# A change to a kernel

A Trainium2 kernel in Tile. Each change is traced through the code before it is run; then its result is given, and at the end why.

## The inputs

From the reference program:

~~~python
D_MODEL = 1024
BATCH = 1
SEQ = 128
DEPTH = 2
DEC_BATCH = 1
DEC_SEQ = 256
PAST_LEN = 128
GRID_W = 64
N_DIR = 2
D_MIX = D_MODEL
GROUP_W = D_MIX // 4
HEAD_DIM = 64
N_HEADS_G = GROUP_W // HEAD_DIM
D_FF = 4 * D_MODEL
MOD_CH = 6
NORM_EPS = 1e-6
LB_FLOOR = 1e-30
RW_LORA_W = 16
RW_LORA_A = 16
RW_LORA_G = 32
RW_GN_EPS = 64e-5
RW_COLS = 3 * GROUP_W + N_DIR * RW_LORA_W + N_DIR * RW_LORA_A + RW_LORA_G
RW_SPLITS = [GROUP_W, 2 * GROUP_W, 3 * GROUP_W, 3 * GROUP_W + N_DIR * RW_LORA_W,
             3 * GROUP_W + N_DIR * RW_LORA_W + N_DIR * RW_LORA_A]
HG_CHUNK = 16
HG_COLS = 5 * GROUP_W
SSD_GROUPS = 2
SSD_STATE = 128
SSD_CHUNK = 64
SS_CONV_CH = GROUP_W + 2 * SSD_GROUPS * SSD_STATE
SS_COLS = GROUP_W + SS_CONV_CH + N_DIR * N_HEADS_G
LRU_C = 8.0
LR_COLS = 2 * GROUP_W
CONV_W = 4
CONV_PAD_L = 2
CONV_PAD_R = 1
P_IN = RW_COLS + HG_COLS + SS_COLS + LR_COLS
kernel_name = 'hybrid_bidir_recurrent_diffusion_step'
_first_inputs = setup_inputs
~~~

The reference program's inputs, by name, type and shape:

~~~text
x_prompt: float32 [1, 128, 1024]
x_sample: float32 [1, 256, 1024]
state_rwkv: float32 [1, 2, 2, 4, 64, 64]
state_hgrn: float32 [1, 2, 2, 4, 64, 64]
state_ssd: float32 [1, 2, 2, 4, 64, 128]
state_lru: float32 [1, 2, 2, 256]
c: float32 [1, 1024]
c_ctx: float32 [1024]
mod_w: float32 [2, 1024, 6144]
mod_b: float32 [2, 6144]
norm_g: float32 [2, 4, 1024]
w_in: float32 [2, 1024, 3688]
w_out: float32 [2, 1024, 1024]
rw_mu: float32 [2, 864]
rw_w0: float32 [2, 2, 256]
rw_w2: float32 [2, 2, 16, 256]
rw_a0: float32 [2, 2, 256]
rw_a2: float32 [2, 2, 16, 256]
rw_g2: float32 [2, 32, 256]
rw_kk: float32 [2, 256]
rw_ka: float32 [2, 256]
rw_rk: float32 [2, 4, 64]
rw_ln_w: float32 [2, 256]
rw_ln_b: float32 [2, 256]
hg_lb: float32 [2, 2, 256]
hg_norm: float32 [2, 256]
ss_conv_w: float32 [2, 4, 768]
ss_conv_b: float32 [2, 768]
ss_dt_bias: float32 [2, 2, 4]
ss_A_log: float32 [2, 2, 4]
ss_D: float32 [2, 4]
ss_norm: float32 [2, 256]
lr_conv_w: float32 [2, 4, 256]
lr_conv_b: float32 [2, 256]
lr_wa: float32 [2, 2, 4, 64, 64]
lr_ba: float32 [2, 2, 256]
lr_wx: float32 [2, 2, 4, 64, 64]
lr_bx: float32 [2, 2, 256]
lr_lam: float32 [2, 2, 256]
mlp_w1: float32 [2, 1024, 4096]
mlp_w2: float32 [2, 4096, 1024]
~~~

## The kernel

This version passes the check below. Parts that the changes do not touch are left out, as marked.

~~~python
import math
from contextlib import ExitStack, contextmanager
import numpy as np
import concourse.bass as bass
import concourse.tile as tile
from concourse import mybir
from concourse._compat import with_exitstack
F32 = mybir.dt.float32
F32R = mybir.dt.float32r
I32 = mybir.dt.int32
AF = mybir.ActivationFunctionType
OP = mybir.AluOpType
AX = mybir.AxisListType
PSUM = bass.MemoryType.PSUM
L = 2
D = 1024
NCTX, NLAT, NT = 128, 256, 384
KT = D // 128
NFF = 32
EPS = 1e-6
GN_EPS = 64e-5
DECAY = math.exp(-0.5)
GELU_C = math.sqrt(2.0 / math.pi)
GAP = 386
NSTASH, HELD = 7, 3
RIGHT = ("hgrn", "ssd", "lru")
ROUND, URGENT, MODS, PSTEP, FIRST = 3000, 24, 0.4, 4, 4
ORD = 9
NAMES = ("sh1", "sc1", "g1", "sh2", "sc2", "g2")
EARLY, BESIDE = (((0, 2, 512), (0, 4, 256)), ()), (((1, 2, 512),), ())
SUMS = ((1, 0), (1, 1), (0, 5), (1, 4)), ((1, 5),)
FRESH = 2
CONV = tuple(range(17, 23)) + (25, 26)
TOK = (0, 130, 258)
LEVELS = (1, 2, 4, 8, 16, 32)
RW0, HG0, SS0, LR0 = 0, 864, 2144, 3176
def _tile_columns():
    r = lambda a, n=128: list(range(a, a + n))
    t = [r(RW0 + 768, 96) + r(SS0 + 1024, 8)]
    t += [r(RW0 + 256), r(RW0 + 384), r(RW0), r(RW0 + 128), r(RW0 + 512), r(RW0 + 640)]
    for p in range(2):
        for part in (2, 3, 0, 1, 4):
            t.append(r(HG0 + part * 256 + p * 128))
    t += [r(SS0 + 256 + 128 * i) for i in range(6)] + [r(SS0 + 128 * i) for i in range(2)]
    t += [r(LR0 + 256 + 128 * i) for i in range(2)] + [r(LR0 + 128 * i) for i in range(2)]
    return t
COLS = _tile_columns()
NTILE = len(COLS)
GROUPS = ("rwkv", "hgrn", "ssd", "lru")
T_HG, T_SS, T_LR = 7, 17, 25
_r = sum((list(range(*{"hgrn": (T_HG, T_SS), "ssd": (T_SS, T_LR), "lru": (T_LR, NTILE)}[k])) for k in RIGHT), [])
ORDER = [0, 1, 3, 5] + _r[:ORD] + [2, 4, 6] + _r[ORD:]
def _constants():
    p = np.arange(128)[:, None]
    j = np.arange(128)[None, :]
    hp, s = p // 64, p % 64
    hj, t = j // 64, j % 64
    same = hp == hj
    c = {}
    c["ident"] = p == j
    c["stack"] = s == np.arange(64)[None, :]
    c["bd"] = same
    c["ones"] = np.ones((128, 128))
    c["le"] = p <= j
    c["ge"] = p >= j
    t = np.arange(64)[None, :]
    c["fm"] = np.concatenate([s < t, s <= t], axis=1)
    c["bm"] = np.concatenate([s > t, s >= t], axis=1)
    up, down = (s % 2 == 0) & (t == s + 1), (s % 2 == 1) & (t == s - 1)
    c["f1"], c["b1"] = -1.0 * np.concatenate([down, up], axis=1), -1.0 * np.concatenate([up, down], axis=1)
    for h in LEVELS:
        block = s // (2 * h) == t // (2 * h)
        if h > 1:
            c[f"wf{h}"] = block & ((s // h) % 2 == 1) & ((t // h) % 2 == 0)
            c[f"wb{h}"] = block & ((s // h) % 2 == 0) & ((t // h) % 2 == 1)
        c[f"a{h}"] = block & (s // h != t // h)
    q = np.arange(128)[:, None]
    c["pick"] = (p % 32 == np.arange(16)[None, :]) & (p < 64)
    c["mix"] = np.concatenate([q < 88, q < 48, q < 8], axis=1)
    return {k: np.asarray(v, np.float32) for k, v in c.items()}
CONST = _constants()
COFF = {}
# ... lines 83 to 86 left out
NCONST = _o
POFF = {}
_o = 0
for _k, _n in (("mu", 7), ("w0", 4), ("a0", 4), ("kk", 2), ("ka", 2), ("rk", 2), ("lnw", 2), ("lnb", 2),
               ("hgn", 2), ("ssn", 2), ("scw", 24), ("scb", 6), ("lcw", 8), ("lcb", 2), ("g1", 8), ("g2", 8),
               ("ba", 4), ("bx", 4), ("lam", 4), ("lb", 4), ("alog", 8), ("dtb", 8), ("dd", 256)):
    POFF[_k] = (_o, _n)
    _o += _n
NPAR = _o
def layout(i):
# ... lines 97 to 126 left out
    def put(nm, v):
        off, n = POFF[nm]
        par[:, :, off:off + n] = v
# ... lines 130 to 137 left out
    for nm, src in (("w0", "rw_w0"), ("a0", "rw_a0"), ("kk", "rw_kk"), ("ka", "rw_ka"), ("rk", "rw_rk"),
                    ("lnw", "rw_ln_w"), ("lnb", "rw_ln_b"), ("hgn", "hg_norm"), ("ssn", "ss_norm"),
                    ("scb", "ss_conv_b"), ("lcb", "lr_conv_b"), ("ba", "lr_ba"), ("bx", "lr_bx"),
                    ("lam", "lr_lam"), ("lb", "hg_lb")):
        put(nm, ch(a[src]))
# ... lines 143 to 156 left out
OUTS = {"yp": (NCTX, D), "ys": (NLAT, D), "n_rw": (128, L, 2, 2, 64), "n_hg": (128, L, 2, 2, 64),
        "n_ss": (128, L, 2, 256), "n_lr": (128, L, 2, 2)}
def returned(r):
    rw = r["n_rw"].reshape(2, 64, L, 2, 2, 64).transpose(2, 3, 4, 0, 5, 1).reshape(1, L, 2, 4, 64, 64)
    hg = r["n_hg"].reshape(2, 64, L, 2, 2, 64).transpose(2, 3, 4, 0, 1, 5).reshape(1, L, 2, 4, 64, 64)
    ss = r["n_ss"].transpose(1, 2, 3, 0).reshape(1, L, 2, 4, 64, 128)
    lr = r["n_lr"].transpose(1, 2, 3, 0).reshape(1, L, 2, 256)
    return (r["yp"].reshape(1, NCTX, D), r["ys"].reshape(1, NLAT, D),
            *(np.ascontiguousarray(v) for v in (rw, hg, ss, lr)))
def finished(flow):
    try:
        while True:
            next(flow)
    except StopIteration as e:
        return e.value
class Tensor:
    def __init__(self, tc):
        self.tc, self.engine, self.last = tc, tc.nc.tensor, None
        self.ordered, self.ns = False, 0.0
    def put(self, ins, left, right):
        size = lambda v: math.prod(v.shape[1:])
# ... lines 178 to 185 left out
        if self.ordered:
            if self.last is not None:
                self.tc.add_manual_dep(ins.ins, self.last.name, mybir.DependencyInfo(
# ... lines 189 to 191 left out
    def matmul(self, out, left, right, **k):
        return self.put(self.engine.matmul(out, left, right, **k), left, right)
    def transpose(self, out, left, right):
        return self.put(self.engine.transpose(out, left, right), left, right)
class Trunk:
    def __init__(self, ctx, tc, a, o):
        self.ctx, self.tc, self.nc, self.a, self.o = ctx, tc, tc.nc, a, o
        nc = tc.nc
        self.T, self.V, self.S, self.G = Tensor(tc), nc.vector, nc.scalar, nc.gpsimd
        pool = lambda name, **k: ctx.enter_context(tc.tile_pool(name=name, **k))
        self.keep = pool("keep", bufs=1)
        self.lay = pool("lay", bufs=1)
        self.wts = pool("wts", bufs=2)
# ... lines 205 to 207 left out
        self.ps = pool("ps", bufs=2, space=PSUM)
        self.n = 0
    def name(self, s):
        self.n += 1
        return f"{s}_{self.n}"
    BANKS = {"pj": 2, "md": 1, "r0": 1, "r1": 1, "r2": 1, "h": 2}
    def bank(self, tag=None):
        if tag is None:
            tag = self.ring[0]
            self.ring.append(self.ring.pop(0))
        return self.ps.tile([128, 512], F32, tag=tag, bufs=self.BANKS[tag], name=self.name(tag))
    def small(self, n, tag, dt=F32, bufs=None):
        k = {} if bufs is None else {"bufs": bufs}
        return self.tiny.tile([128, n], dt, tag=tag, name=self.name(tag), **k)
    def c(self, nm):
        o, n = COFF[nm]
        return self.cst[:, o:o + n]
    def p(self, nm, i=None, n=1):
        o, w = POFF[nm]
        if i is None:
            return self.par[self.l][:, o:o + w]
        return self.par[self.l][:, o + i:o + i + n]
    def rsqrt(self, m, n, tag):
        V = self.V
        b = self.small(n, tag + "b", I32)
        y = self.small(n, tag + "y")
        mh = self.small(n, tag + "m")
        t = self.small(n, tag + "t")
        V.tensor_scalar(b, m.bitcast(I32), 1, None, op0=OP.logical_shift_right)
        V.tensor_scalar(y.bitcast(I32), b, -1.0, float(0x5F3759DF), op0=OP.mult, op1=OP.add)
# ... lines 238 to 246 left out
    def start(self):
        nc, a = self.nc, self.a
        self.cst = self.keep.tile([128, NCONST], F32, name="cst")
        nc.sync.dma_start(self.c("ident"), a["cst"][:, 0:128])
        self.par = [self.keep.tile([128, NPAR], F32, name=f"par{l}") for l in range(L)]
        self.csil = self.keep.tile([128, KT, 32], F32, name="csil")
        cond = self.lay.tile([128, KT, 32], F32, tag="row", name="cond")
        nc.sync.dma_start(cond, a["cond"])
        self.home = [a["xp"], a["xs"][0:128], a["xs"][128:256]]
        sg = self.lay.tile([128, KT, 32], F32, tag="mb", name="condsg")
# ... lines 257 to 259 left out
        self.unit1 = self.keep.tile([128, 64], F32, name="unit1")
        self.G.memset(self.unit1, 0.0)
        self.G.memset(self.unit1[:, 31:32], 1.0)
        self.pick = self.keep.tile([128, 16], F32R, name="pick")
        h = self.begin()
        self.reset = self.keep.tile([128, NT], F32, name="reset")
# ... lines 266 to 268 left out
    def begin(self):
        nc, a, V, T = self.nc, self.a, self.V, self.T
        h = self.split_buffers()
        scale, sh = (self.lay.tile([128, KT, 2], F32, tag=t, name=self.name(t)) for t in ("scale", "sh"))
        W, nk = D // 2, KT // 2
        with self.tc.tile_pool(name="first", bufs=1) as pool, self.tc.tile_pool(name=self.name("np"), bufs=2) as self.np:
            ws, mbs, xs = [], [], []
            for f in range(2):
                for k in range(KT):
                    w = pool.tile([128, 2, W], F32, tag=f"w{f}_{k}", name=self.name("w"))
# ... lines 279 to 284 left out
                    if f == 0 and k % 2 and k < 7:
                        t = k // 2
                        x = pool.tile([128, D], F32, tag=f"x{t}", name=self.name("x"))
                        nc.sync.dma_start(x, self.home[t])
                        xs.append(x)
                    if k == 5:
                        mb = self.np.tile([64, W], F32, tag="mb", name=self.name("mb"))
# ... lines 292 to 299 left out
            for f in range(2):
# ... lines 301 to 305 left out
                row = self.np.tile([64, W], F32, tag="row", name=self.name("row"))
# ... lines 307 to 319 left out
    def state(self, nm, sh):
        t = self.mp.tile([128] + sh, F32, tag=nm, name=self.name(nm))
        self.nc.sync.dma_start(t, self.a[nm][:, self.l])
        return t
    def unit(self, src, pool=None, bufs=2):
        raw = self.wts.tile([128, 1024], F32, tag="raw", name=self.name("raw"), bufs=2)
        self.nc.sync.dma_start(raw, src)
        return self.split_tile(pool or self.wts, "w", raw, 1024, bufs)
    def prepare(self, srcs):
        self.fresh = [self.unit(src, self.ahead, FRESH) for src in srcs]
    def rows_steps(self, w, h, last=None):
        ps = self.bank("pj")
# ... lines 332 to 344 left out
    def rows_by_tokens(self, w, h, last):
        return finished(self.rows_steps(w, h, last))
    def projection(self, l, n, h):
        early = l and n in ORDER[:FRESH]
        w = self.fresh.pop(0) if early else self.unit(self.a["win"][l, n])
        ps = yield from self.rows_steps(w, h, 2 if early else None)
        t = self.stash.tile([128, GAP + 3], F32, tag="st", name=self.name("st"), bufs=NSTASH)
# ... lines 352 to 361 left out
    def tokens_by_cols(self, acc, w, x, t, first, last):
        (whi, wlo), (xh, xl) = w, x
        s = slice(t * 128, t * 128 + 128)
        for a, ww, st, sp in ((xh, whi, first, False), (xh, wlo, False, False), (xl, whi, False, last)):
            for n in range(2):
                self.T.matmul(acc[n], a[:, s], ww[:, n * 512:n * 512 + 512], start=st, stop=sp)
    def accumulate(self, acc, parts, first, held=0, pool=None, along=iter(())):
# ... lines 369 to 375 left out
        def finish(t):
            for i, (w, x) in enumerate(kept):
                self.tokens_by_cols(acc[t], w, x, t, first and i + n == 0, i == held - 1)
            return acc[t]
        return finish
    def modulation(self, l, v, W, hold, pool, bufs):
        ps = self.bank("md")[:, :W]
        mb = self.modulation_bias(l, v, W, self.lay)
        for k in range(KT):
            w = []
            for q in range(W // 256):
                tag, dt = ("mw", F32) if pool is not self.ahead else (("wh", "wl")[(k + q) % 2], F32R)
                w.append(pool.tile([128, 1024], dt, tag=tag, name=self.name("mw"), bufs=bufs).bitcast(F32))
# ... lines 389 to 397 left out
    def modulation_sums(self, l, v, hold, pool, bufs=3):
        V, T, W = self.V, self.T, 256
        mb = self.modulation_bias(l, v, W, pool)
        acc = pool.tile([128, 2, 1024], F32, tag="ma", name=self.name("ma"), bufs=2)
        for k in range(KT):
            w = pool.tile([128, 1024], F32, tag="ms", name=self.name("ms"), bufs=bufs)
# ... lines 404 to 412 left out
        ps = self.bank("pj")[:, :W]
# ... lines 414 to 418 left out
    def modulation_bias(self, l, v, W, pool):
        mb = pool.tile([128, 512], F32, tag="mb", name=self.name("mb"))[:, :W]
        src = self.a["mod_b"][l]
        self.nc.sync.dma_start(mb, bass.AP(tensor=src.tensor, offset=src.offset + 1024 * v, ap=[[W, 4], [0, 32], [1, W]]))
        return mb
    def modulated(self, l, v, W, hold, ps, mb, pool):
        nc, a = self.nc, self.a
        row = pool.tile([128, 512], F32, tag="row", name=self.name("row"))[:, :W]
        self.V.tensor_add(row, ps, mb)
        n = 1024 // W
        for q in range(W // 256):
            nm, j, t = NAMES[v + q], q * n, row
            r = slice(32 * j, 32 * (j + n))
            if nm[:2] != "sh":
                t = pool.tile([128, 512], F32, tag="mb", name=self.name("gp"))[:, :W]
# ... lines 434 to 439 left out
    def inverse_rms(self, halves):
        acc = self.small(2, "nacc", bufs=6)
        for i, v in enumerate(halves):
            junk = self.np.tile([128, 512], F32, tag="junk", name=self.name("junk"), bufs=1)
            self.S.activation(junk, v, AF.Square, scale=1.0 / 32, accum_out=acc[:, i:i + 1])
        V = self.V
# ... lines 446 to 450 left out
        V.scalar_tensor_tensor(t, y, mh, y, op0=OP.mult, op1=OP.mult)
        V.scalar_tensor_tensor(y, t, 1.5, y, op0=OP.add, op1=OP.mult)
        return y
    def split_buffers(self):
        return tuple(self.hp.tile([128, KT, NT], F32R, tag=t, name=self.name(t)) for t in ("hhi", "hlo"))
    def turn_over(self, x, banks):
        r = self.inverse_rms([x[:, 512 * n:512 * n + 512] for n in range(2)])
        diag = self.np.tile([128, 128], F32, tag="diag", name=self.name("diag"))
        self.V.tensor_scalar(diag, self.c("ident"), r, None, op0=OP.mult)
        for k in range(KT):
            c = slice(k % 4 * 128, k % 4 * 128 + 128)
            self.T.matmul(banks[k // 4][:, c], x[:, k * 128:k * 128 + 128], diag, start=True, stop=True)
    def modulate(self, t, ks, banks, hhi, hlo, scale, sh):
        j = 0 if t == 0 else 1
        s = slice(t * 128, t * 128 + 128)
        h = self.np.tile([128, ks.stop - ks.start, 128], F32, tag="h", name=self.name("h"), bufs=3)
        for k in range(ks.start, ks.stop):
            pt = banks[k // 4][:, k % 4 * 128:k % 4 * 128 + 128]
            self.S.activation(hhi[:, k, s], pt, AF.Identity, bias=sh[:, k, j:j + 1], scale=scale[:, k, j:j + 1])
            self.V.tensor_scalar(h[:, k - ks.start, :], pt, scale[:, k, j:j + 1], sh[:, k, j:j + 1], op0=OP.mult, op1=OP.add)
        self.V.tensor_sub(hlo[:, ks, s], h, hhi[:, ks, s].bitcast(F32))
    def prenorm(self, x, t, pt, hhi, hlo, scale, sh):
# ... lines 473 to 478 left out
        for q in range(2):
            xs.append(self.np.tile([128, 512], F32, tag=f"xs{q}", name=self.name("xs"), bufs=1))
            (self.G if q else self.V).tensor_mul(xs[q], halves[q], scale[:, j, 512 * q:512 * q + 512])
        r = self.inverse_rms(halves)
        diag = self.np.tile([128, 128], F32, tag="diag", name=self.name("diag"))
        self.V.tensor_scalar(diag, self.c("ident"), r, None, op0=OP.mult)
# ... lines 485 to 493 left out
    def postnorm(self, x, acc, gate, t):
        j = 0 if t == 0 else 1
        ys = []
        for n in range(2):
            y = self.np.tile([128, 512], F32, tag="pn", name=self.name("pn"), bufs=3)
            self.V.tensor_mul(y, acc[n], gate[:, j, 512 * n:512 * n + 512])
            ys.append(y)
        r = self.inverse_rms(acc)
        for n in range(2):
            v = x[:, 512 * n:512 * n + 512]
            self.V.scalar_tensor_tensor(v, ys[n], r, v, op0=OP.mult, op1=OP.add)
    def acc_banks(self, tags):
        return [[self.bank(b) for b in bs] for bs in tags]
    def split_tile(self, pool, tag, v, n, bufs=1):
        hi = pool.tile([128, n], F32R, tag=tag + "h", name=self.name(tag + "h"), bufs=bufs)
        lo = pool.tile([128, n], F32R, tag=tag + "l", name=self.name(tag + "l"), bufs=bufs)
        self.S.activation(hi, v, AF.Copy)
        self.V.tensor_sub(lo, v, hi.bitcast(F32))
        return hi, lo
    def mlp(self, l, h, fp, held, pool, tags, beside, room, sums):
        a, acc = self.a, None
        for half in range(2):
            parts = []
            for f in range(NFF // 2):
# ... lines 518 to 520 left out
                r = fp.tile([128, NT], F32, tag="relu", name=self.name("relu"), bufs=2)
# ... lines 522 to 536 left out
    def residual(self, gate, then, order, side="left", bufs=3):
        nc = self.nc
        rows = lambda v: bass.AP(tensor=v.tensor, offset=v.offset, ap=[[0, 128], [D, 2], [1, D]])
        with self.tc.tile_pool(name=self.name("np"), bufs=2, side=side, reuse_waits="tile") as self.np:
            home, queue, x = self.home, list(order), {}
            def load():
                t = queue.pop(0)
                x[t] = self.np.tile([128, D], F32, tag="x", name=self.name("x"), bufs=bufs)
                nc.sync.dma_start(x[t], home[t])
            for _ in range(bufs):
                load()
            g = self.np.tile([128, 2, D], F32, tag="gate", name=self.name("gate"), bufs=1)
            nc.sync.dma_start(g, rows(gate))
            if then:
                self.home = [self.tc.dram_tile([128, D], F32, name=self.name("xd")) for t in range(3)]
                h = self.split_buffers()
                scale = self.np.tile([128, 2, D], F32, tag="scale", name=self.name("scale"), bufs=1)
                nc.sync.dma_start(scale, rows(then[1]))
                raw, sh = (self.np.tile([128, 128], dt, tag=t, name=self.name(t), bufs=1) for t, dt in (("shr", F32), ("sh", F32R)))
# ... lines 556 to 562 left out
            def step(t, acc, tags):
                self.postnorm(x[t], acc, g, t)
                for c in [slice(0, D)] if then else [slice(0, 512), slice(512, D)]:
                    nc.sync.dma_start(self.home[t][:, c], x[t][:, c])
                if then:
                    self.prenorm(x[t], t, [self.bank(b) for b in tags], *h, scale, sh)
                if queue:
                    load()
            yield step, h
    def layer(self, l, h):
# ... lines 573 to 575 left out
        pool = lambda nm, side="left": self.tc.tile_pool(name=f"{nm}{l}", bufs=1, side=side, reuse_waits="tile")
# ... lines 577 to 593 left out
    def run(self):
        self.mods = [{} for _ in range(L)]
        h = self.start()
        for l in range(L):
            h = self.layer(l, h)
    def softplus(self, x, n, tag):
        V = self.V
        y, t, q = (self.small(n, tag + k) for k in ("y", "t", "q"))
        V.tensor_scalar(t, x, -1.0, None, op0=OP.mult)
        V.tensor_tensor(t, t, x, op=OP.max)
        self.S.activation(y, t, AF.Exp, scale=-1.0)
        V.tensor_scalar(t, y, 2.0, None, op0=OP.add)
        V.reciprocal(t, t)
# ... lines 607 to 611 left out
        V.scalar_tensor_tensor(q, q, 1.0, y, op0=OP.add, op1=OP.mult)
        V.tensor_scalar(t, x, 0.0, None, op0=OP.max)
        V.scalar_tensor_tensor(q, q, 2.0, t, op0=OP.mult, op1=OP.add)
        return q
    def parameters(self):
        V, S = self.V, self.S
        keep = lambda n, nm: self.keep.tile([128, n], F32, name=nm)
        par = lambda l, nm: self.par[l][:, POFF[nm][0]:POFF[nm][0] + POFF[nm][1]]
        self.spn, self.aneg, self.kab = [], [], []
        for l in range(L):
            x = self.small(4, "px")
            V.tensor_scalar(x, par(l, "lam"), -1.0, None, op0=OP.mult)
            t = keep(4, f"spn{l}")
            V.tensor_scalar(t, self.softplus(x, 4, "sp"), -8.0, None, op0=OP.mult)
            self.spn.append(t)
            t = keep(8, f"aneg{l}")
            S.activation(t, par(l, "alog"), AF.Exp)
            V.tensor_scalar(t, t, -1.0, None, op0=OP.mult)
            self.aneg.append(t)
            t = keep(2, f"kab{l}")
            V.tensor_scalar(t, par(l, "ka"), -1.0, 1.0, op0=OP.mult, op1=OP.add)
            self.kab.append(t)
        mx, tot, cum = self.small(4, "lbm"), self.small(4, "lbt"), self.small(4, "lbc")
        V.tensor_tensor(mx, par(0, "lb"), par(1, "lb"), op=OP.max)
        e = []
        for l in range(L):
            t = self.small(4, "lbe", bufs=L)
            V.tensor_sub(t, par(l, "lb"), mx)
            S.activation(t, t, AF.Exp)
            e.append(t)
        V.tensor_add(tot, e[0], e[1])
        V.reciprocal(tot, tot)
# ... lines 644 to 647 left out
        for l in range(L):
# ... lines 649 to 653 left out
            V.tensor_scalar(f, f, 1e-30, None, op0=OP.max)
            self.lbf.append(f)
            self.lbo.append(o)
    def mt(self, shape, tag, bufs=1, dt=F32):
        return self.mp.tile(shape, dt, tag=tag, name=self.name(tag), bufs=bufs)
    def conv(self, x, w, b, out):
        self.S.activation(out, x[:, 0:GAP], AF.Identity, bias=b, scale=w[0])
        for j in range(1, 4):
            self.V.scalar_tensor_tensor(out, x[:, j:j + GAP], w[j], out, op0=OP.mult, op1=OP.add)
    def lru(self, l):
        V, S, T = self.V, self.S, self.T
# ... lines 665 to 671 left out
        yb = out = self.mo.tile([128, 2, NT], F32, tag="o_lr", name=self.name("o_lr"))
        for hf in range(2):
            S.activation(yb[:, hf, :], (yield from self.need(T_LR + 2 + hf))[:, :NT], AF.Copy)
        r, i, a = (self.mt([128, 4, GAP], k) for k in ("lr", "li", "la"))
        for g, dst, bias in ((0, r, "ba"), (1, i, "bx")):
            for q in range(4):
                ps = self.bank()
                T.matmul(ps[:, :GAP], lrw[:, (g * 4 + q) * 128:(g * 4 + q + 1) * 128], xc[:, q % 2, :],
                         start=True, stop=True)
                S.activation(dst[:, q, :], ps[:, :GAP], AF.Sigmoid, bias=self.p(bias, q))
                if q % 2:
                    yield 1
        self.made["gates"] = True
        t = self.mt([128, 4, GAP], "lt")
        for q in range(4):
            sc = self.spn[l][:, q:q + 1]
            S.activation(t[:, q, :], r[:, q, :], AF.Tanh, scale=sc)
        for q in range(4):
            sc = self.spn[l][:, q:q + 1]
            S.activation(a[:, q, :], r[:, q, :], AF.Exp, scale=sc)
        yield 1
        S.activation(r, a, AF.Square)
        V.scalar_tensor_tensor(t, r, 1.0, t, op0=OP.add, op1=OP.mult)
# ... lines 695 to 716 left out
        V.tensor_scalar(y2, y2, 0.044715, 1.0, op0=OP.mult, op1=OP.add)
        V.tensor_mul(y2, y2, yb)
        S.activation(y2, y2, AF.Tanh, scale=GELU_C)
        V.scalar_tensor_tensor(yb, y2, 1.0, yb, op0=OP.add, op1=OP.mult)
# ... lines 721 to 727 left out
        return out
    def heads(self, out, lhsT, rhs, start=True, stop=True):
        for r in (slice(0, 64), slice(64, 128)):
            self.T.matmul(out[r], lhsT[r], rhs[r], start=start, stop=stop)
    def flips(self, out, z):
        for r in (slice(0, 64), slice(64, 128)):
            self.T.matmul(out[r], z[r], self.c("stack")[r], start=True, stop=True)
    def lora_tile(self):
        if self.lora is None:
            self.lora = self.rwkv_shift(0, (yield from self.need(0)), self.mo.tile([128, NT], F32, tag="lora", name=self.name("lora")))
            self.S.activation(self.lora[0:32, :], self.lora[0:32, :], AF.Tanh)
            self.S.activation(self.lora[64:96, :], self.lora[64:96, :], AF.Sigmoid)
        return self.lora
    def shift_parameters(self):
        V = self.V
        self.omu, self.mua, self.mub = self.small(7, "omu"), self.small(3, "mua"), self.small(3, "mub")
        V.tensor_scalar(self.omu, self.p("mu"), -1.0, 1.0, op0=OP.mult, op1=OP.add)
        for j, n in enumerate((4, 2, 6)):
            V.tensor_mul(self.mua[:, j:j + 1], self.p("mu", n), self.c("mix")[:, j:j + 1])
            V.tensor_sub(self.mub[:, j:j + 1], self.p("mu", n), self.mua[:, j:j + 1])
    def channel_rms(self, vs, sqt):
        T = self.T
# ... lines 750 to 754 left out
        for i in range(3):
            for hf in range(2):
                T.matmul(ss[:, i:i + 1], sqs[hf][:, i * 128:i * 128 + 128], self.onec, start=hf == 0, stop=hf == 1)
        m = self.small(3, "crm")
        self.V.tensor_scalar(m, ss[:, 0:3], 1.0 / 256, EPS, op0=OP.mult, op1=OP.add)
        r = self.rsqrt(m, 3, "cr")
        yield from self.rest(1, 1)
        bc = self.bank()
        for i in range(3):
            T.transpose(bc[:, i * 128:i * 128 + 128], r[:, i:i + 1].to_broadcast([128, 128]), self.c("ident"))
        return bc
    def rest(self, n, kind):
        for _ in range(n + 1):
            yield kind
    def ssd_steps(self, l):
        V, S, T = self.V, self.S, self.T
# ... lines 771 to 774 left out
        for i in range(3):
            T.transpose(tp[:, i * 128:i * 128 + 128], lt[:, i * 128:i * 128 + 128], self.c("ident"))
        x8 = self.small(24, "dtx")
        x3 = x8.rearrange("p (i e) -> p i e", i=3)
        V.tensor_add(x3, tp[:, :384].rearrange("p (i c) -> p i c", i=3)[:, :, 96:104],
                     self.p("dtb")[:, None, :].to_broadcast([128, 3, 8]))
        dt = self.softplus(x8, 24, "dt").rearrange("p (i d h) -> p d i h", i=3, d=2)
        an = self.small(24, "dta")
        a3 = an.rearrange("p (i e) -> p i e", i=3)
        V.tensor_mul(an.rearrange("p (i d h) -> p d i h", i=3, d=2)[:, 0], dt[:, 0],
                     self.aneg[l][:, None, 0:4].to_broadcast([128, 3, 4]))
        V.tensor_mul(an.rearrange("p (i d h) -> p d i h", i=3, d=2)[:, 1], dt[:, 1],
                     self.aneg[l][:, None, 4:8].to_broadcast([128, 3, 4]))
        yield from self.rest(2, 1)
        cps = self.bank()
        T.matmul(cps[:, 0:12], self.c("le"), a3[:, :, 0:4], start=True, stop=True)
        T.matmul(cps[:, 12:24], self.c("ge"), a3[:, :, 4:8], start=True, stop=True)
        T.matmul(cps[:, 24:48], self.c("ones"), an, start=True, stop=True)
        ac = self.small(24, "dac")
        V.tensor_copy(ac, cps[:, 0:24])
        ac4 = ac.rearrange("p (d i h) -> p d i h", d=2, i=3)
        w, ea, et = self.small(24, "dw"), self.small(24, "dea"), self.small(24, "det")
        w4, ea4, et4 = (z.rearrange("p (d i h) -> p d i h", d=2, i=3) for z in (w, ea, et))
        tv = cps[:, 24:48].rearrange("p (i d h) -> p d i h", i=3, d=2)
        for d in range(2):
            V.tensor_copy(et4[:, d], tv[:, d])
        V.tensor_sub(w, et, ac)
        S.activation(w, w, AF.Exp)
        for d in range(2):
            V.tensor_mul(w4[:, d], w4[:, d], dt[:, d])
        S.activation(ea, ac, AF.Exp)
        S.activation(et, et, AF.Exp)
        self.decays = dt, ac4, w4, ea4, et4
        yield 1
    def ssd(self, l):
        V, S, T = self.V, self.S, self.T
        s0 = self.state("s_ss", [2, 256])
        yield lambda: self.decays is not None
        dt, ac4, w4, ea4, et4 = self.decays
        xbc = []
        for n in range(6):
            acc = self.mt([128, GAP], f"sx{n}")
            self.conv((yield from self.need(T_SS + n)), [self.p("scw", 6 * j + n) for j in range(4)], self.p("scb", n), acc)
            sg = self.mt([128, 512], "sxb2")[:, :GAP]
            S.activation(sg, acc, AF.Sigmoid)
            V.tensor_mul(acc, acc, sg)
            xbc.append(acc)
            yield 1
        zs = []
        for hf in range(2):
            ps = yield from self.need(T_SS + 6 + hf)
            z = self.mt([128, NT], f"sz{hf}")
            S.activation(z, ps[:, :NT], AF.Sigmoid)
            V.tensor_mul(z, z, ps[:, :NT])
            zs.append(z)
            yield 1
        yT = [None, None]
        out = self.mo.tile([128, 2, NT], F32, tag="o_ss", name=self.name("o_ss"))
        vs = [out[:, hf, :] for hf in range(2)]
        xt, bt = [], []
        for i in range(3):
            tk = slice(TOK[i], TOK[i] + 128)
            pt = self.bank()
            for q in range(4):
                T.transpose(pt[:, q * 128:q * 128 + 128], xbc[q][:, tk], self.c("ident"))
            both = self.mt([128, 512], f"sxb{i}")
            S.activation(both, pt, AF.Copy)
            xt.append(both[:, :256])
            bt.append(both[:, 256:])
            yield 1
        def state_change(d, i):
            xw = self.mt([128, 4, 64], "sxw")
            V.tensor_mul(xw, xt[i].rearrange("p (h e) -> p h e", h=4),
                         w4[:, d, i, :, None].to_broadcast([128, 4, 64]))
            yield 1
            ps = self.bank()
            for g in range(2):
                T.matmul(ps[:, g * 128:g * 128 + 128], bt[i][:, g * 128:g * 128 + 128],
                         xw[:, 2 * g:2 * g + 2, :], start=True, stop=True)
            return ps
        prev = {(0, 1): s0[:, 0, :], (1, 2): s0[:, 1, :]}
        for d, i, n in ((0, 1, 2), (1, 2, 1)):
            sn = self.mt([128, 256], f"ssn{d}")
            ps = yield from state_change(d, i)
            V.tensor_mul(sn.rearrange("p (h e) -> p h e", h=4), s0[:, d, :].rearrange("p (h e) -> p h e", h=4),
                         et4[:, d, i, :, None].to_broadcast([128, 4, 64]))
            V.tensor_add(sn, sn, ps[:, :256])
            prev[d, n] = sn
        nst = self.mt([128, 2, 256], "snst")
        for d in range(2):
            S.activation(nst[:, d, :], (yield from state_change(d, 0))[:, :256], AF.Copy)
        self.nc.sync.dma_start(self.o["n_ss"][:, l], nst)
        yield 1
        for i in range(3):
            tk = slice(TOK[i], TOK[i] + 128)
            cb = self.bank()
            for g in range(2):
                T.matmul(cb[:, g * 128:g * 128 + 128], xbc[2 + g][:, tk], xbc[4 + g][:, tk], start=True, stop=True)
            ms = []
            for d in range(2):
                cm = self.mt([128, 2, 128], f"scm{d}")
                V.tensor_mul(cm, cb[:, :256].rearrange("p (g t) -> p g t", g=2),
                             self.c("le" if d == 0 else "ge")[:, None, :].to_broadcast([128, 2, 128]))
                rows = self.bank()
                ex = self.mt([128, 4, 128], f"sex{d}")
                for h in range(4):
                    T.transpose(rows[:, h * 128:h * 128 + 128], ac4[:, d, i, h:h + 1].to_broadcast([128, 128]),
                                self.c("ident"))
                for h in range(4):
                    V.tensor_scalar(ex[:, h, :], rows[:, h * 128:h * 128 + 128], ac4[:, d, i, h:h + 1], 0.0,
                                    op0=OP.subtract, op1=OP.min)
                S.activation(ex, ex, AF.Exp)
                for h in range(4):
                    V.scalar_tensor_tensor(ex[:, h, :], ex[:, h, :], dt[:, d, i, h:h + 1], cm[:, h // 2, :],
                                           op0=OP.mult, op1=OP.mult)
                ms.append(ex)
                yield 1
            yd = self.bank()
            for h in range(4):
                for d in range(2):
                    T.matmul(yd[:, h * 64:h * 64 + 64], ms[d][:, h, :], xt[i][:, h * 64:h * 64 + 64],
                             start=d == 0, stop=d == 1)
            y = self.mt([128, 4, 64], "sy")
            yf = y.rearrange("p h e -> p (h e)")
            V.tensor_mul(yf, xt[i], self.p("dd"))
            V.tensor_add(yf, yf, yd[:, :256])
            if i:
                yo = self.bank()
                for d in range(2):
                    for g in range(2):
                        c = slice(d * 256 + g * 128, d * 256 + g * 128 + 128)
                        T.matmul(yo[:, c], xbc[4 + g][:, tk], prev[d, i][:, g * 128:g * 128 + 128],
                                 start=True, stop=True)
                for d in range(2):
                    t = self.mt([128, 4, 64], "syo")
                    V.tensor_mul(t, yo[:, d * 256:d * 256 + 256].rearrange("p (h e) -> p h e", h=4),
                                 ea4[:, d, i, :, None].to_broadcast([128, 4, 64]))
                    V.tensor_add(y, y, t)
            yield 1
            yt = self.bank()
            for hf in range(2):
                T.transpose(yt[:, hf * 128:hf * 128 + 128], yf[:, hf * 128:hf * 128 + 128], self.c("ident"))
            for hf in range(2):
                c = slice(i * 128, i * 128 + 128)
# ... lines 919 to 923 left out
    def hgrn(self, l):
        V, S, T, G = self.V, self.S, self.T, self.G
# ... lines 926 to 929 left out
        W = 2 * (NT + 32)
        def across(z, d, n, o=0):
            return z[:, o:o + 2 * n].rearrange("p (i x) -> p i x", i=2)[:, :, 0:d]
        def sides(z, h, lo=0, hi=NT):
            v = across(z, hi, NT + h)[:, :, lo:hi]
            return v.rearrange("p i (b u t) -> p b i u t", u=2, t=h)[:, :, :, 0, :]
        out = self.mo.tile([128, 2, NT], F32, tag="o_hg", name=self.name("o_hg"))
        os, gs = [out[:, p, :] for p in range(2)], []
        for p in range(2):
            F, K, Q = (self.mt([128, W], n) for n in ("hF", "hK", "hQ"))
# ... lines 940 to 953 left out
            vi = self.mt([128, NT], "hi")
            S.activation(vi, ps[:, :NT], AF.Copy)
            ps = yield from self.need(T_HG + 5 * p + 4)
            sg = self.mt([128, NT], f"hg{p}")
            S.activation(sg, ps[:, :NT], AF.Sigmoid)
            V.scalar_tensor_tensor(sg, sg, self.p("hgn", p), ps[:, :NT], op0=OP.mult, op1=OP.mult)
            gs.append(sg)
            yield 0
            pv = self.bank()
            for c in range(6):
                self.flips(pv[:, c * 64:c * 64 + 64], vi[:, c * 64:c * 64 + 64])
            vc = self.mt([128, 6, 64], "hvc")
            S.activation(vc.rearrange("p c t -> p (c t)"), pv[:, :NT], AF.Copy)
            G.tensor_add(vi, K[:, 0:NT], K[:, NT:2 * NT])
            att = self.mt([128, 6, 64], "hatt")
# ... lines 969 to 972 left out
            V.tensor_mul(att, ps[:, :NT].rearrange("p (c t) -> p c t", c=6),
                         stack[:, None, :].to_broadcast([128, 6, 64]))
            tot = F
            for h in LEVELS:
                n = NT // h
                k = self.mt([128, NT], "hk", 2)
                S.activation(k.rearrange("p (b i t) -> p b i t", i=2, t=h), sides(K, h), AF.Copy)
                yield 0
                ps = self.bank()
                for c in range(6):
                    s = slice(c * 64, c * 64 + 64)
                    self.heads(ps[:, s], k[:, s], sides(Q, h, c * 64, c * 64 + 64))
                V.copy_predicated(att, self.c(f"a{h}").bitcast(I32)[:, None, :].to_broadcast([128, 6, 64]),
                                  ps[:, :NT].rearrange("p (c t) -> p c t", c=6))
                other = across(tot, n - 1, n - 1, 1)[:, :, ::2].rearrange("p i b -> p b i")
                same = across(tot, n, n + 1)[:, ::-1, ::2].rearrange("p i b -> p b i")
                bc = [128, n // 2, 2, h]
                V.tensor_mul(sides(K, h), sides(K, h), other[:, :, :, None].to_broadcast(bc))
                G.tensor_mul(sides(Q, h), sides(Q, h), same[:, :, :, None].to_broadcast(bc))
                nt = self.mt([128, n + 2], f"ht{h}")
                V.tensor_mul(nt[:, 0:n], tot[:, 0:2 * n:2], tot[:, 1:2 * n:2])
# ... lines 994 to 997 left out
            for d, need in enumerate(needs):
                ps = self.bank()
                for j, c in enumerate(need):
                    self.flips(ps[:, j * 64:j * 64 + 64], K[:, d * NT + c * 64:d * NT + c * 64 + 64])
                kts.append(self.mt([128, NT], "hi" if d else "hq"))
                S.activation(kts[d][:, :320], ps[:, :320], AF.Copy)
            yield 0
            for d, need in enumerate(needs):
# ... lines 1006 to 1026 left out
            for c in range(6):
                o = po[:, c * 64:c * 64 + 64]
                more = [(prev[d, c], Q[:, (1 - d) * NT + c * 64:(1 - d) * NT + c * 64 + 64])
                        for d in range(2) if (d, c) in prev]
                self.heads(o, vc[:, c, :], att[:, c, :], True, not more)
                for j, (state, q) in enumerate(more):
                    self.heads(o, state, q, False, j == len(more) - 1)
            S.activation(os[p], po[:, :NT], AF.Copy)
            yield 0
        self.nc.sync.dma_start(self.o["n_hg"][:, l], nst)
# ... lines 1037 to 1041 left out
    def rwkv_shift(self, n, raw, out):
        V = self.V
        raw = raw[:, :NT]
# ... lines 1045 to 1051 left out
        def add(kind, m):
            o, i = {"prev": (c(out, 1, 128), c(raw, 0, 127)), "next": (c(out, 0, 127), c(raw, 1, 128)),
                    "left": (g(out, 1, 64), g(raw, 0, 63)), "right": (g(out, 0, 63), g(raw, 1, 64)),
                    "up": (c(out, 192, 384), c(raw, 128, 320)), "down": (c(out, 128, 320), c(raw, 192, 384))}[kind]
            V.scalar_tensor_tensor(o, i, m, o, op0=OP.mult, op1=OP.add)
# ... lines 1057 to 1062 left out
    def rwkv(self, l):
        V, S, T, G, nc = self.V, self.S, self.T, self.G, self.nc
# ... lines 1065 to 1070 left out
        def lora(slot, p, t=slice(0, NT)):
            r = slice(32 * (slot // 2), 32 * (slot // 2) + 32)
            c = (slot % 2) * 256 + p * 128
            ps = self.bank()
            ps = ps[:, :t.stop - t.start]
            T.matmul(ps, lw[r, c:c + 128], la[r, t], start=True, stop=True)
            return ps
        out = self.outs["rwkv"] = self.mo.tile([128, 2, NT], F32, tag="o_rw", name=self.name("o_rw"))
# ... lines 1079 to 1081 left out
        def vecs(p, d):
            v = yield from self.rwkv_vectors(l, p, d, lora, ready[p], ks[p])
            self.scans[p, d] = v, ready[p][4], s0[:, d, p, :], y[p], nst[:, d, p, :]
# ... lines 1085 to 1101 left out
    def rwkv_inputs(self, p):
        V, S, T = self.V, self.S, self.T
        ident = self.c("ident")
# ... lines 1105 to 1116 left out
        ps = self.bank()
# ... lines 1118 to 1121 left out
        ps = self.bank()
# ... lines 1123 to 1130 left out
        ps = self.bank()
# ... lines 1132 to 1135 left out
    def rwkv_bonus(self, p, ready, ks):
        kt, rt, vt, kk, vc = ready
        b = self.mt([128, NT], "rb", 3)
        self.V.scalar_tensor_tensor(b, rt, self.p("rk", p), ks, op0=OP.mult, op1=OP.mult)
        yield 1
        ps = self.bank()
        self.T.matmul(ps[:, :NT], self.c("bd"), b, start=True, stop=True)
        self.V.tensor_mul(vt, vt, ps[:, :NT])
    def rwkv_output(self, p, lora, bonus, ytok, out, g=None):
        V, S, T = self.V, self.S, self.T
# ... lines 1146 to 1151 left out
        V.tensor_reduce(sm, y, axis=AX.X, op=OP.add)
        V.scalar_tensor_tensor(y, sm[:, :, None].to_broadcast([128, n, 64]), -1.0 / 64, y, op0=OP.mult, op1=OP.add)
        S.activation(sq, y, AF.Square)
        V.tensor_reduce(vr, sq, axis=AX.X, op=OP.add)
# ... lines 1156 to 1159 left out
        ps = self.bank()
# ... lines 1161 to 1167 left out
    def rwkv_vectors(self, l, p, d, lora, ready, ks):
        V, S, G = self.V, self.S, self.G
# ... lines 1170 to 1172 left out
        S.activation(b, lora(d, p), AF.Sigmoid, bias=self.p("w0", 2 * d + p))
        S.activation(a, lora(2 + d, p), AF.Sigmoid, bias=self.p("a0", 2 * d + p))
        seq = b if d == 0 else b[:, ::-1]
        V.tensor_tensor_scan(seq, self.reset, seq, 0.0, op0=OP.mult, op1=OP.add)
        S.activation(e, b, AF.Exp, scale=-DECAY)
        S.activation(ei, b, AF.Exp, scale=DECAY)
# ... lines 1179 to 1187 left out
    def rwkv_thread(self, w):
        while self.groups:
            p, d, g = self.groups.pop(0)
            yield lambda: (p, d) in self.scans
            yield from self.rwkv_group(w, p, d, g)
    def rwkv_group(self, w_, p, d, g):
        V, S, T = self.V, self.S, self.T
        vecs, vc, s0, y, nst = self.scans[p, d]
        vc, y = vc[:, 2 * g:2 * g + 2, :], y[:, 2 * g:2 * g + 2, :]
        before = {0: None, 1 + d: s0}
        mt = lambda shape, tag: self.mt(shape, f"{tag}{w_}")
# ... lines 1199 to 1210 left out
        ps, pt = self.bank(), self.bank()
# ... lines 1212 to 1294 left out
        ps = self.bank()
# ... lines 1296 to 1308 left out
    def projections(self, l, h):
        order = list(ORDER)
        while order:
            while len(self.turns) >= NSTASH and self.turns[-NSTASH] not in self.taken:
                yield False
            n = order.pop(0)
            if l == 0 and n == ORDER[2]:
                self.nc.sync.dma_start(self.cst[:, 128:], self.a["cst"][:, 128:])
                self.S.activation(self.pick, self.c("pick"), AF.Copy)
            for _ in self.projection(l, n, h):
                yield True
    def modulations(self, parts, pool, bufs):
        for k, v, W in parts:
            for _ in self.modulation(k, v, W, self.mods[k], pool, bufs):
                yield True
    def need(self, n):
        yield lambda: n in self.made
        self.taken.add(n)
        return self.made[n]
    def mixers(self, l, h):
# ... lines 1329 to 1333 left out
        pool = lambda nm, side: self.tc.tile_pool(name=f"{nm}{l}", bufs=1, side=side, reuse_waits="tile")
        def right():
            for nm in RIGHT:
                with pool(nm, "right") as self.mp:
                    self.outs[nm] = yield from getattr(self, nm)(l)
# ... lines 1339 to 1362 left out
            def supply(f, goal, most=1 << 30):
                n = 0
                while self.T.ns < goal and n < most and next(flow[f], False):
                    n += 1
                return n
# ... lines 1368 to 1396 left out
    def outward(self):
        return [2 * GROUPS.index(k) + j for k in RIGHT for j in range(2)]
    def tail(self, l):
        a, m = self.a, self.mods[l]
        tags, tiles = (("pj", "pj"), ("h", "h"), ("md", "r2")), (0, 2, 1)
        acc = self.acc_banks(tags)
        def split(v, n):
            hi, lo = (self.stash.tile([128, GAP + 3], F32, tag="st", name=self.name("o"), bufs=NSTASH)[:, :n].bitcast(F32R)
                      for _ in range(2))
            self.S.activation(hi, v, AF.Copy)
            self.V.tensor_sub(lo, v, hi.bitcast(F32))
            return hi, lo
# ... lines 1409 to 1422 left out
        self.T.ordered = False
# ... lines 1424 to 1434 left out
def trunk_kernel(ctx, tc, a, o):
    Trunk(ctx, tc, a, o).run()
def build(shapes):
    import concourse.bacc as bacc
    nc = bacc.Bacc("TRN2", target_bir_lowering=False, num_devices=1, dynamic_dma_scratch_size=1024)
    a = {k: nc.dram_tensor(f"in_{k}_dram", s, F32, kind="ExternalInput").ap() for k, s in shapes.items()}
    o = {k: nc.dram_tensor(f"out_{k}_dram", s, F32, kind="ExternalOutput").ap() for k, s in OUTS.items()}
    with tile.TileContext(nc) as tc:
        trunk_kernel(tc, a, o)
    return nc
def kernel(**inputs):
    from concourse.bass_utils import run_bass_kernel_spmd
    arrays = layout(inputs)
    nc = build({k: v.shape for k, v in arrays.items()})
    r = run_bass_kernel_spmd(nc, [{f"in_{k}_dram": v for k, v in arrays.items()}], core_ids=[0])
    return returned({k: r.results[0][f"out_{k}_dram"] for k in OUTS})
~~~

## The check

Each version is built for the chip and then run in the instruction-level simulator with its race detector on. The run must end, and the outputs must be finite and agree with the reference within bounds. A version can fail by a data race, a semaphore race, a deadlock, NaN or inf, wrong values, a read of memory that it has not written, or a refusal by the build. The simulator fills memory that was never written with NaN and refuses most reads of bytes that still belong to an earlier tile. Tile gives a tile its slot at its first write; tiles of one tag take their slots in the order in which the code first writes them, while other ready work may be reordered; a deadlock over slots is found when the kernel is built. The race detector takes semaphore waits and drains, with what follows from them, as order. Queue order serves between TensorE's matmuls and transposes, except in the row-tile case below; on another engine it does not order a compute instruction's write after an earlier compute instruction's read, whatever the distance. It also counts as data races, when nothing orders them, two engines on one PSUM bank and 32-partition quadrant, reads included; two matmuls from different row tiles of one tiling mode into one bank and quadrant; and two Pool instructions in which different Q7 cores both read or both write the same 16 partitions, the cores being counted from each operand's start partition. A wait on an engine's compute instruction covers its earlier compute instructions. Most reads of SBUF or PSUM bytes last written under another tensor's name are refused, padding included.

## Change 1, to the kernel above

~~~diff
--- before.py
+++ after.py
@@ -63,6 +63,7 @@
     c["ones"] = np.ones((128, 128))
     c["le"] = p <= j
     c["ge"] = p >= j
+    c["nle"], c["nge"] = -1e30 * (p > j), -1e30 * (p < j)
     t = np.arange(64)[None, :]
     c["fm"] = np.concatenate([s < t, s <= t], axis=1)
     c["bm"] = np.concatenate([s > t, s >= t], axis=1)
@@ -792,7 +793,9 @@
         T.matmul(cps[:, 24:48], self.c("ones"), an, start=True, stop=True)
         ac = self.small(24, "dac")
         V.tensor_copy(ac, cps[:, 0:24])
-        ac4 = ac.rearrange("p (d i h) -> p d i h", d=2, i=3)
+        nac = self.small(24, "dna")
+        V.tensor_scalar(nac, ac, -1.0, None, op0=OP.mult)
+        ac4, nac4 = (z.rearrange("p (d i h) -> p d i h", d=2, i=3) for z in (ac, nac))
         w, ea, et = self.small(24, "dw"), self.small(24, "dea"), self.small(24, "det")
         w4, ea4, et4 = (z.rearrange("p (d i h) -> p d i h", d=2, i=3) for z in (w, ea, et))
         tv = cps[:, 24:48].rearrange("p (i d h) -> p d i h", i=3, d=2)
@@ -804,13 +807,13 @@
             V.tensor_mul(w4[:, d], w4[:, d], dt[:, d])
         S.activation(ea, ac, AF.Exp)
         S.activation(et, et, AF.Exp)
-        self.decays = dt, ac4, w4, ea4, et4
+        self.decays = dt, (ac4, nac4), w4, ea4, et4
         yield 1
     def ssd(self, l):
         V, S, T = self.V, self.S, self.T
         s0 = self.state("s_ss", [2, 256])
         yield lambda: self.decays is not None
-        dt, ac4, w4, ea4, et4 = self.decays
+        dt, (ac4, nac4), w4, ea4, et4 = self.decays
         xbc = []
         for n in range(6):
             acc = self.mt([128, GAP], f"sx{n}")
@@ -870,29 +873,26 @@
             cb = self.bank()
             for g in range(2):
                 T.matmul(cb[:, g * 128:g * 128 + 128], xbc[2 + g][:, tk], xbc[4 + g][:, tk], start=True, stop=True)
-            ms = []
+            ms, xd = [], []
             for d in range(2):
-                cm = self.mt([128, 2, 128], f"scm{d}")
-                V.tensor_mul(cm, cb[:, :256].rearrange("p (g t) -> p g t", g=2),
-                             self.c("le" if d == 0 else "ge")[:, None, :].to_broadcast([128, 2, 128]))
                 rows = self.bank()
+                T.matmul(rows, self.c("ident"), self.c(("nle", "nge")[d])[:, None, :].to_broadcast([128, 4, 128]), start=True, stop=False)
+                for h in range(4):
+                    T.matmul(rows[:, h * 128:h * 128 + 128], ac4[:, d, i, h:h + 1].to_broadcast([128, 128]), self.c("ident"),
+                             start=False, stop=h == 3)
                 ex = self.mt([128, 4, 128], f"sex{d}")
                 for h in range(4):
-                    T.transpose(rows[:, h * 128:h * 128 + 128], ac4[:, d, i, h:h + 1].to_broadcast([128, 128]),
-                                self.c("ident"))
-                for h in range(4):
-                    V.tensor_scalar(ex[:, h, :], rows[:, h * 128:h * 128 + 128], ac4[:, d, i, h:h + 1], 0.0,
-                                    op0=OP.subtract, op1=OP.min)
-                S.activation(ex, ex, AF.Exp)
-                for h in range(4):
-                    V.scalar_tensor_tensor(ex[:, h, :], ex[:, h, :], dt[:, d, i, h:h + 1], cm[:, h // 2, :],
-                                           op0=OP.mult, op1=OP.mult)
+                    S.activation(ex[:, h, :], rows[:, h * 128:h * 128 + 128], AF.Exp, bias=nac4[:, d, i, h:h + 1])
+                xd.append(self.mt([128, 4, 64], f"sxd{d}"))
+                V.tensor_mul(xd[d], xt[i].rearrange("p (h e) -> p h e", h=4), dt[:, d, i, :, None].to_broadcast([128, 4, 64]))
+                ex4 = ex.rearrange("p (g h) t -> p g h t", g=2)
+                V.tensor_mul(ex4, ex4, cb[:, :256].rearrange("p (g t) -> p g t", g=2)[:, :, None, :].to_broadcast([128, 2, 2, 128]))
                 ms.append(ex)
                 yield 1
             yd = self.bank()
             for h in range(4):
                 for d in range(2):
-                    T.matmul(yd[:, h * 64:h * 64 + 64], ms[d][:, h, :], xt[i][:, h * 64:h * 64 + 64],
+                    T.matmul(yd[:, h * 64:h * 64 + 64], ms[d][:, h, :], xd[d][:, h, :],
                              start=d == 0, stop=d == 1)
             y = self.mt([128, 4, 64], "sy")
             yf = y.rearrange("p h e -> p (h e)")
~~~

### Trace

**Step 1. The hunks in order.**
- Hunk 1 adds constants `nle` and `nge`, each [128,128], inside `CONST`. The constant tile grows by 256 columns (1 KiB per partition).
- Hunk 2 adds the tiny tile `dna` (24 columns) holding -ac, with view `nac4`.
- Hunk 3 passes `(ac4, nac4)` through `self.decays` and unpacks it in `ssd`.
- Hunk 4 rewrites the mask and decay block. `scm{d}` is gone and `sxd{d}` ([128,4,64]) appears. `rows` is built by five matmuls, ScalarE applies Exp with a bias, and `cb` is read after that. `yd` takes `xd[d]`.

**Step 2. Do the new constants shift or miss their load?** `c["ident"]` stays first, so `a["cst"][:, 0:128]` still loads it. The rest arrives by `self.cst[:, 128:]` at `n == ORDER[2]`, the same load that brings `le`. The offset lines 83 to 86 are left out; `NCONST = _o` ends their running sum. At `nle` time `p` is [128,1] and `j` is [1,128], because `t` is rebound only after the new line. Closed for shape and load.

**Step 3. Is the mask the right way round?** `cb` is `xbc[2+g]`.T @ `xbc[4+g]`, so partition is s and column is t. The old d=0 mask `le` kept p <= j. `nle` is -1e30 at p > j, its complement. d=1 has `ge` kept and `nge` at p < j. Both agree.

**Step 4. Values in `rows`.** The first matmul is ident.T @ mask, N = 4*128 = 512 fp32, exactly one bank. For head h, the left operand is ac broadcast along its columns and the right is ident, so column n receives ac[n], the value the old transpose delivered. Unmasked places hold ac[t] plus zero; masked places hold about -1e30, finite. The products 0 * -1e30 are zeros, not NaN. Exp of -1e30 + nac is 0. Dropping `min` matters only where the kept difference is positive: ac is a running sum of negative terms and the kept side only adds more, so the difference is at most rounding. No inf arises.

**Step 5. PSUM bits.** `start=True` over all 512 columns clears the bank and sets every bit. Each of the four slices has `start=False`, so it adds once. Only h=3 has stop; by the Trainium skill's PSUM page `last_mm` has no observable effect on hardware, and hardware allows a synchronised read of a partial sum. All operands span 128 partitions, so no different row tiles meet. The accumulation is right.

**Step 6. Operand legality.** `V.tensor_mul(ex4, ex4, cb...)` has one PSUM input, within the limit of one for VectorE. Its shape [128,2,2,128] has three free dimensions; `V.tensor_mul(sides(K, h), ...)` in `hgrn` uses the same instruction with three. ScalarE reads PSUM with a [128,1] bias. The matmul's 0-step right operand is an ordinary moving pattern. `ex4` index g*2+h matches the old `h // 2`. dt multiplies `xt` per s and h, which the sum over s permits. Nothing refused here.

**Step 7. Space.** `scm0` and `scm1` were 2*128*4 = 1024 bytes each; `sxd0` and `sxd1` are 4*64*4 = 1024 bytes each. The pool is unchanged; the constants add 1 KiB and `dna` adds little. The total cannot be formed from the printed lines.

**Step 8. How long is the bank of `cb` held, and on what does its release depend?** Before the change, the last read of `cb` was `V.tensor_mul(cm, cb...)` at d=1. It needed only `cb`, a constant and the slot `scm1`, whose earlier reader was VectorE in the previous i. No later matmul stood in front of it.

Now the last read is the d=1 `V.tensor_mul(ex4, ex4, cb...)`. It needs `S.activation(ex...)`, which needs the five d=1 `rows` matmuls. Those come after the `yield 1` that ends d=0. So `cb` is released only after TensorE work emitted beyond a yield.

**Step 9. Can the bank be asked for in between?** `self.bank()` takes `self.ring[0]` and rotates. First trip, i=0: `cb` takes ring place 0, d=0 `rows` takes place 1, then the yield lets other flows run. With a ring of n single-slot places and m banks taken by others, d=1 `rows` takes place (2+m) mod n.
- If n=2 and m=0, `rows` takes place 0. Its first write waits for `cb`, and `cb` waits for that `rows`: a cycle.
- If n=3 and m=0, it takes place 2, and no cycle exists.
- If n=5 and m=3, it takes place 0: the same cycle.
- If m is larger, another flow's tile X takes place 0 first. X waits for `cb`. `Tensor.put` adds a dependence on `self.last` when `self.ordered`, so the d=1 `rows` matmul is placed after X's matmul, and `cb` waits for `rows`: again a cycle.

A tag "h" with two slots gives the same result when two such slots form the whole ring.

**Step 10. Does a printed line bound n and m?** The ring's contents and `visit` are in left-out parts of `mixers`. `BANKS` allows r0, r1, r2 and two of h beside pj and md. The visible flows (`lru`, `hgrn`, `ssd_steps`, `state_change`) read each bank before the next yield, or by instructions that need no later matmul. That fits a ring shared among the flows with an ordered TensorE. `rwkv_thread(w)` runs in several instances beside the right side, and `ps, pt = self.bank(), self.bank()` takes two banks together. Three or more takings between the two `rows` are then plausible, over i=0,1,2 and two layers. A private ring of three or more would escape. This stays open.

**Step 11. Remaining order.** `sxd{d}` has one slot; its next write at i+1 waits for the `yd` matmuls of i, which are already emitted before it. `yd` is taken after both reads of `cb`. `nac` is written by VectorE before `self.decays` is set, and Tile tracks the read on ScalarE. These close. No unordered access appears.

**Step 12. Weighing.** Values, masks, bits, operands and first writes hold up. The one serious hazard is the `cb` bank, whose release now waits on matmuls emitted after a yield, where the old reads did not. If the ring wraps to `cb`'s place in that interval and its tag has one slot, the build finds a slot cycle. The ring's length is not printed, so the forecast leans to deadlock with real doubt; a pass would rest on a ring that cannot wrap between `cb` and the d=1 `rows`.

Verdict before the run: it deadlocks (chance of passing: 45 in 100).

### Result

The version deadlocked.

~~~text
DeadlockException: Deadlock detected!
Tile sxd0_2294_11798 (needed by I-11799, InstTensorTensor from kernel.py::887) is waiting for a slot of tag 'sxd0' of pool 'ssd1' (bufs=1); all of that tag's slots are held by sxd0_2263_11658.
Tile sxd1_2301_11852 (needed by I-11853, InstTensorTensor from kernel.py::887) is waiting for a slot of tag 'sxd1' of pool 'ssd1' (bufs=1); all of that tag's slots are held by sxd1_2274_11701.
Tile sy_2309_11883 (needed by I-11884, InstTensorTensor from kernel.py::899) is waiting for a slot of tag 'sy' of pool 'ssd1' (bufs=1); all of that tag's slots are held by sy_2281_11750.
Tile wh_2379_12203 (needed by I-12205, InstActivation from kernel.py::511) is waiting for a slot of tag 'wh' of pool 'wts' (bufs=2); all of that tag's slots are held by wh_2252_11596, wh_2349_12062.
Tile raw_2446_12468 (needed by I-12469, InstDMACopy from kernel.py::327) is waiting for a slot of tag 'raw' of pool 'wts' (bufs=2); all of that tag's slots are held by raw_2378_12201, raw_2381_12207.
Tile r1_2272_11690 (needed by I-11691, InstMatmult from kernel.py::194) is waiting for a slot of tag 'r1' of pool 'ps' (bufs=1); all of that tag's slots are held by r1_2260_11644.
If the tiles on a line above must be live at the same time, raise bufs= for their tag or give some of them another tag.
  line 1448, in kernel: nc = build({k: v.shape for k, v in arrays.items()})
  line 1442, in build: with tile.TileContext(nc) as tc:
~~~

## Trying a fix

Step 9 found this fault as a possibility. Counting names from `sxd0_2263` and `sxd1_2274`, `r1_2260` is `cb` and `r1_2272` is the d=1 `rows`, whose matmul I-11691 waits. The other waiting tiles likely follow. The repair takes `cb` after the d=1 `rows`.

~~~diff
--- before.py
+++ after.py
@@ -871,7 +871,4 @@
         for i in range(3):
             tk = slice(TOK[i], TOK[i] + 128)
-            cb = self.bank()
-            for g in range(2):
-                T.matmul(cb[:, g * 128:g * 128 + 128], xbc[2 + g][:, tk], xbc[4 + g][:, tk], start=True, stop=True)
             ms, xd = [], []
             for d in range(2):
@@ -886,7 +883,12 @@
                 xd.append(self.mt([128, 4, 64], f"sxd{d}"))
                 V.tensor_mul(xd[d], xt[i].rearrange("p (h e) -> p h e", h=4), dt[:, d, i, :, None].to_broadcast([128, 4, 64]))
-                ex4 = ex.rearrange("p (g h) t -> p g h t", g=2)
-                V.tensor_mul(ex4, ex4, cb[:, :256].rearrange("p (g t) -> p g t", g=2)[:, :, None, :].to_broadcast([128, 2, 2, 128]))
                 ms.append(ex)
+                if d == 1:
+                    cb = self.bank()
+                    for g in range(2):
+                        T.matmul(cb[:, g * 128:g * 128 + 128], xbc[2 + g][:, tk], xbc[4 + g][:, tk], start=True, stop=True)
+                    for m in ms:
+                        m4 = m.rearrange("p (g h) t -> p g h t", g=2)
+                        V.tensor_mul(m4, m4, cb[:, :256].rearrange("p (g t) -> p g t", g=2)[:, :, None, :].to_broadcast([128, 2, 2, 128]))
                 yield 1
             yd = self.bank()
~~~

Both readers of `cb` now need only matmuls emitted before its own, and no yield lies between its taking and its last read, so a wrapped ring cannot close this cycle. The count of banks, the yields and the SBUF tiles stay the same. The order of ring places shifts, and values were never compared in the failed build: the partial stop flags and the finite mask remain the risk. A pass is likely. Chance of passing: 85 in 100.

The patched version passed the check.

The pass confirms that the build finds no slot cycle once `cb` is taken after the d=1 `rows`, and that the outputs agree with the reference within the bounds; the patched version was not run on a chip. The patch cures the fault for the check and keeps the whole change. In the written order the d=0 multiply by `cb` now comes after the d=1 `rows` matmuls.

## Why change 1 failed

The deciding rule is that a tile of a tag with one slot can be first written only after the last use of the tile that holds the slot. `BANKS` gives `r1` one slot, and the message shows the d=1 `rows` waiting there for `cb`, whose last read waits for those same `rows`. In the kernel before the change, `V.tensor_mul(cm, cb...)` needed no later matmul, so the ring could come round to that bank without a cycle.

On a chip. The build stops while the instructions are being ordered, so no program exists and nothing reaches a chip.

The trace in hindsight. The forecast before the run was right. Step 8 and the single-slot count of step 9 decided it and hold. The last sentence of step 9 is false: with two slots of one tag a new tile takes whichever slot is free, and the d=0 `rows` frees its slot without any d=1 matmul, so the d=1 `rows` need not wait for `cb`.

Step 2 gives an idle reason, since rebinding `t` touches neither `p` nor `j`, and the `visit` of step 10 is in no printed line. Recounted: 512 columns fill a bank; `scm{d}` and `sxd{d}` are 1024 bytes each; the constants add 256 columns, 1 KiB; places 2+m modulo n hold.

Steps 9 and 10 left the ring's length open and assumed an ordered TensorE, since parts of `mixers` and `put` are left out. The result settles that the d=1 `rows` asked for the slot of `cb`. That is step 9's direct case, place (2+m) mod n equal to 0, which needs no tile X of another flow in the cycle. The patched version passes with the same masks, bias and accumulation, which supports steps 3 to 6; its SBUF tiles are those of the change, so step 7's space fits too.

To carry over. When a change makes the last use of a tile wait for instructions written later, check whether those instructions, or work that they wait for, need the slot which that tile still holds.
